# A change to a kernel

A Trainium2 kernel in raw Bass. Each change is traced through the code before it is run; then its result is given, and at the end why.

## The inputs

From the reference program:

~~~python
D_MODEL = 1024
BATCH = 1
SEQ = 256
DEPTH = 2
MIX_WIDTH = D_MODEL
DN_HEAD_DIM = 128
DN_WIDTH = D_MODEL // 2
DN_HEADS = DN_WIDTH // DN_HEAD_DIM
SB_HEAD_DIM = 64
SB_WIDTH = MIX_WIDTH - DN_WIDTH
SB_HEADS = SB_WIDTH // SB_HEAD_DIM
CONV_K = 4
CHUNK = 64
SB_BLOCK = 128
D_FF = 2816
N_EXPERTS = 8
TOP_K = 2
D_FF_EXPERT = 3584
N_DENSE = (DEPTH + 1) // 2
N_MOE = DEPTH // 2
EPS = 1e-6
IN_SPLITS = (DN_WIDTH, DN_WIDTH, DN_WIDTH, DN_WIDTH, DN_HEADS, DN_HEADS, SB_WIDTH, SB_WIDTH, SB_WIDTH)
P_IN = sum(IN_SPLITS)
kernel_name = "hybrid_deltanet_stickbreaking_moe"
_drawn_inputs = setup_inputs
def setup_inputs(seed: int = 0) -> dict:
    key = jax.random.key(seed)
    ks = jax.random.split(key, 19)
    def normal(k, shape, scale):
        return jax.random.normal(k, shape, jnp.float32) * scale
    def gain(k, shape):
        return 1.0 + 0.05 * jax.random.normal(k, shape, jnp.float32)
    x = normal(ks[0], (BATCH, SEQ, D_MODEL), 1.0)
    norm_mix_pre = gain(ks[1], (DEPTH, D_MODEL))
    norm_mix_post = gain(ks[2], (DEPTH, D_MODEL))
    norm_ffn_pre = gain(ks[3], (DEPTH, D_MODEL))
    norm_ffn_post = gain(ks[4], (DEPTH, D_MODEL))
    w_in = normal(ks[5], (DEPTH, D_MODEL, P_IN), D_MODEL ** -0.5)
    conv_w = normal(ks[6], (DEPTH, CONV_K, 3 * DN_WIDTH), CONV_K ** -0.5)
    dn_a_log = jnp.log(jax.random.uniform(ks[7], (DEPTH, DN_HEADS), jnp.float32, 1.0, 16.0))
    dt = jnp.exp(jax.random.uniform(ks[8], (DEPTH, DN_HEADS), jnp.float32, math.log(1e-3), math.log(1e-1)))
    dn_dt_bias = dt + jnp.log(-jnp.expm1(-dt))
    dn_norm_w = gain(ks[9], (DEPTH, DN_HEAD_DIM))
    sb_norm_w = gain(ks[10], (DEPTH, SB_HEAD_DIM))
    w_out = normal(ks[11], (DEPTH, MIX_WIDTH, D_MODEL), MIX_WIDTH ** -0.5)
    ffn_w_gate = normal(ks[12], (N_DENSE, D_MODEL, D_FF), D_MODEL ** -0.5)
    ffn_w_up = normal(ks[13], (N_DENSE, D_MODEL, D_FF), D_MODEL ** -0.5)
    ffn_w_down = normal(ks[14], (N_DENSE, D_FF, D_MODEL), D_FF ** -0.5)
    router_w = normal(ks[15], (N_MOE, D_MODEL, N_EXPERTS), D_MODEL ** -0.5)
    moe_w_gate = normal(ks[16], (N_MOE, N_EXPERTS, D_MODEL, D_FF_EXPERT), D_MODEL ** -0.5)
    moe_w_up = normal(ks[17], (N_MOE, N_EXPERTS, D_MODEL, D_FF_EXPERT), D_MODEL ** -0.5)
    moe_w_down = normal(ks[18], (N_MOE, N_EXPERTS, D_FF_EXPERT, D_MODEL), D_FF_EXPERT ** -0.5)
    return {"x": x, "norm_mix_pre": norm_mix_pre, "norm_mix_post": norm_mix_post,
            "norm_ffn_pre": norm_ffn_pre, "norm_ffn_post": norm_ffn_post, "w_in": w_in,
            "conv_w": conv_w, "dn_a_log": dn_a_log, "dn_dt_bias": dn_dt_bias, "dn_norm_w": dn_norm_w,
            "sb_norm_w": sb_norm_w, "w_out": w_out, "ffn_w_gate": ffn_w_gate, "ffn_w_up": ffn_w_up,
            "ffn_w_down": ffn_w_down, "router_w": router_w, "moe_w_gate": moe_w_gate,
            "moe_w_up": moe_w_up, "moe_w_down": moe_w_down}
def setup_inputs(seed=0):
    import zlib
    import numpy as np
    out = dict(_drawn_inputs(seed))
    spreads = {}
    factors = {}
    for name, (base, spread) in spreads.items():
        noise = np.random.default_rng([zlib.crc32(name.encode()), seed]).standard_normal(out[name].shape)
        drawn = base * np.exp(spread * noise) if base else spread * noise
        out[name] = __import__('jax').numpy.asarray(drawn.astype(out[name].dtype))
    for name, factor in factors.items():
        out[name] = (out[name] * factor).astype(out[name].dtype)
    return out
~~~

## The kernel

This version passes the check below. Parts that the changes do not touch are left out, as marked.

~~~python
from contextlib import ExitStack
import numpy as np
import concourse.bass as bass
from concourse import mybir
F32 = mybir.dt.float32
BF16 = mybir.dt.bfloat16
I32 = mybir.dt.int32
ALU = mybir.AluOpType
ACT = mybir.ActivationFunctionType
AX_X = mybir.AxisListType.X
P = 128
D = 1024
KD = D // P
T = 256
TT = T // P
DEPTH = 2
DN_H, DN_D = 4, 128
DN_W = DN_H * DN_D
SB_H, SB_D = 8, 64
NPR = TT * DN_H
D_FF = 2816
N_EXP = 8
FF_E = 3584
EPS = 1e-6
SLOTS = 88
ROUND_LIMITS = (SLOTS, 2 * SLOTS)
# ... lines 27 to 34 left out
MOE_AT = tuple(sum(MOE_TILES[:c]) for c in range(MOE_CH))
# ... lines 36 to 47 left out
UNIT = 2048
N_OWN = NSLOT * SLOT // UNIT
N_UNIT = N_OWN + 4
# ... lines 51 to 62 left out
UNITS = {u: n for n, u in enumerate(unit_queue())}
LAST_UNIT = {}
for _u, _n in UNITS.items():
    LAST_UNIT[_u[:3]] = _n
# ... lines 67 to 73 stand in the diff
C_TRI = C_UINC + P
C_SB = C_TRI + P
C_LVL = C_SB + 3 * P
C_IOTA = C_LVL + LEVELS * P
C_W8 = C_IOTA + SLOTS
# ... lines 79 to 81 left out
CONV_ROWS = DEPTH * CONV_K * CONV_T
# ... lines 83 to 99 left out
def build(nc, x_in, consts, norm_mix_pre, norm_mix_post, norm_ffn_pre, norm_ffn_post, w_in, conv_w,
          dn_a_log, dn_dt_bias, dn_norm_w, sb_norm_w, w_out, ffn_gate, ffn_up, ffn_down, router_w,
          moe_gate, moe_up, moe_down, out):
    with ExitStack() as ctx:
        def sb(name, cols, dt=F32):
            return ctx.enter_context(nc.sbuf_tensor(name, [P, cols], dt))
        def sem(name):
            return ctx.enter_context(nc.semaphore(name))
        ps = ctx.enter_context(nc.psum_tensor("ps", [P, 8, 512], F32))
        def bank(b, n=1):
            return ps[:, b:b + n, :].rearrange("p b c -> p (b c)")
# ... lines 111 to 118 left out
        late = sb("late", (N_UNIT - N_OWN) * UNIT + 512)
# ... lines 120 to 128 left out
        DR_sb = sb("DR_sb", NPR * P)
        LT_sb = sb("LT_sb", NPR * P)
        AT_sb = sb("AT_sb", NPR * P)
        X_sb = sb("X_sb", NPR * P)
        XT_sb = sb("XT_sb", NPR * P)
# ... lines 134 to 137 left out
        sbe = sb("sbe", 3 * P)
# ... lines 139 to 141 left out
        rounds_i = sb("rounds_i", 1, I32)
        def v3(t, a, lo=0, n=None):
            n = n or t.shape[1] - lo
            return t[:, lo:lo + n].rearrange("p (a b) -> p a b", a=a)
        ident = cst[:, C_ID:C_ID + P]
# ... lines 147 to 149 left out
        ustrict = cst[:, C_SB:C_SB + P]
        ones = cst[:, C_SB + P:C_SB + 2 * P]
        iota = cst[:, C_IOTA:C_IOTA + SLOTS]
        w8 = cst[:, C_W8:C_W8 + N_EXP]
        xv = v3(x_sb, TT)
        hv = v3(h_sb, TT)
        hT = v3(hT_sb, KD)
        mixT = hT
        def wT(h):
            return (wT01, DR_sb, wT45, wpost)[h // 2][:, h % 2 * 3 * P:(h % 2 + 1) * 3 * P]
        qk = qk_sb[:, :].rearrange("p (h k t) -> p h k t", h=DN_H, k=2)
        vT = v3(X_sb, DN_H)
        bv = v3(bv_sb, NPR)
        kend = v3(kend_sb, DN_H)
        sq_v, sk_v = v3(sbq, 4), v3(sbk, 4)
        DR, LT, AT, X, XT = (v3(t, NPR) for t in (DR_sb, LT_sb, AT_sb, X_sb, XT_sb))
        DF = XT
        diag_g, diag_b = LT, AT
        BT = v3(BM, NPR, 0, NPR * P)
        M1 = v3(BM, NPR, NPR * P, NPR * P // 2)
        squares = v3(BM, 8)
        Vn = v3(Vn_sb, NPR)
        S = v3(SR, DN_H, 0, DN_H * P)
        RH1 = v3(SR, DN_H, DN_H * P, DN_H * P)
        zm = v3(sbz, 2)
# ... lines 175 to 182 stand in the diff
        def cols(n):
            at[0] += n
            return small[:, at[0] - n:at[0]]
        ssx, rsx, ssum = cols(2 * TT), cols(TT), cols(TT)
        mhalf = cols(16)
        negA = cols(2 * DN_H)
        nsum, rn = cols(16), cols(16)
        ba = cols(16)
        aa, sabs, sln, spl, g_log = cols(8), cols(8), cols(8), cols(8), cols(8)
        eb, beta = cols(8), cols(8)
        gsum = cols(16)
        gdiff, egl, kcoef = cols(4), cols(4), cols(4)
# ... lines 195 to 204 stand in the diff
        ffn_sg = v3(AT_sb, 4)
        moe_y = h_sb
        moe_yv = v3(h_sb, TT)
        xgT = [v3(wpost, KD, 0, KD * SLOTS), v3(AT_sb, KD, TT * SLOTS, KD * SLOTS)]
# ... lines 209 to 215 stand in the diff
        y_tok = BM[0:SLOTS, D:2 * D]
        yT = v3(hT_sb, KD, 0, KD * SLOTS)
        ring_landed = [sem(f"ring_landed{i}") for i in range(NSLOT)]
        ring_used = sem("ring_used")
        unit_landed = [sem(f"unit_landed{i}") for i in range(N_UNIT)]
        unit_used = sem("unit_used")
        x_landed = [sem(f"x_landed{t}") for t in range(TT)]
        consts_landed, rows_landed, heads_landed, router_landed = (
            sem(n) for n in ("consts_landed", "rows_landed", "heads_landed", "router_landed"))
        wpost_landed, wpostf_landed, out_landed = (sem(n) for n in ("wpost_landed", "wpostf_landed", "out_landed"))
        params_ps, params_ready, half_ready, expA, negA_ready = (
            sem(n) for n in ("params_ps", "params_ready", "half_ready", "expA", "negA_ready"))
        ss_ready, rstd_mean, rstd_ready, h_dve, h_act = (
            sem(n) for n in ("ss_ready", "rstd_mean", "rstd_ready", "h_dve", "h_act"))
        hT_ps, hT_dve, hT_act = (sem(n) for n in ("hT_ps", "hT_dve", "hT_act"))
        proj_done, conv_base, conv_taps, conv_silu, qk_squares, z_gate, ba_copied, sb_copied = (
            sem(n) for n in ("proj_done", "conv_base", "conv_taps", "conv_silu", "qk_squares", "z_gate",
                             "ba_copied", "sb_copied"))
        norms_ps, norms_sum, norms_ready, v_ps, kT_ps = (
            sem(n) for n in ("norms_ps", "norms_sum", "norms_ready", "v_ps", "kT_ps"))
        gate_in, gate_exp, gates_ready, gcum_ps, gcum_ready, gexp_ready, coef_ready, bv_ready, kend_ready = (
            sem(n) for n in ("gate_in", "gate_exp", "gates_ready", "gcum_ps", "gcum_ready", "gexp_ready",
                             "coef_ready", "bv_ready", "kend_ready"))
        diag_ready, bc_ps, decay_in, decay_exp, decay_ready, betadecay_ready, kk_ps, LT_ready, AT_ready = (
            sem(n) for n in ("diag_ready", "bc_ps", "decay_in", "decay_exp", "decay_ready",
                             "betadecay_ready", "kk_ps", "LT_ready", "AT_ready"))
        BT_ready, M1_ps, M1_ready, XM_ps, XTM_ps, X_ready, XT_ready = (
            sem(n) for n in ("BT_ready", "M1_ps", "M1_ready", "XM_ps", "XTM_ps", "X_ready", "XT_ready"))
        vnew_ps, vnew_ready, state_ps, state_ready, ks_ps, rhs1_ready, dno_ps = (
            sem(n) for n in ("vnew_ps", "vnew_ready", "state_ps", "state_ready", "ks_ps", "rhs1_ready", "dno_ps"))
        dn_out, dn_rstd_in, dn_rstd, mixed_dn = (sem(n) for n in ("dn_out", "dn_rstd_in", "dn_rstd", "mixed_dn"))
        sbz_ps, sbz_ready, sb_soft, sb_softplus, sb_keep, sbc_ps, sb_expo, sb_weight, sb_wmask, sbo_ps = (
            sem(n) for n in ("sbz_ps", "sbz_ready", "sb_soft", "sb_softplus", "sb_keep", "sbc_ps", "sb_expo",
                             "sb_weight", "sb_wmask", "sbo_ps"))
        sb_sq, sb_ss, sb_rstd_in, sb_rstd, mixed_sb = (
            sem(n) for n in ("sb_sq", "sb_ss", "sb_rstd_in", "sb_rstd", "mixed_sb"))
# ... lines 252 to 270 stand in the diff
            return ap.unsqueeze(1).broadcast_to([ap.shape[0], n, ap.shape[1]])
        def slot_of(n):
            return ring[:, (n % NSLOT) * SLOT:(n % NSLOT + 1) * SLOT]
# ... lines 274 to 281 left out
        def unit_of(n):
# ... lines 283 to 287 left out
            if i < 10:
                return late[:, (i - 6) * UNIT:(i - 5) * UNIT]
# ... lines 290 to 302 left out
        def per_round(r, n, a_round):
            return r * a_round + n
# ... lines 305 to 322 left out
        def half(h):
            return slice(h * 512, (h + 1) * 512)
# ... lines 325 to 332 left out
        def _(sp_):
# ... lines 334 to 345 left out
            def load_rows(n, ranges, src):
                free_slot(n)
                dst = in_cols(n, sum(b - a for a, b in ranges))
                src = src.rearrange("(k p) c -> p k c", p=P)
# ... lines 350 to 390 left out
            def moe_loads(r, first):
                for (kind, e, c, j), n in UNITS.items():
# ... lines 393 to 396 left out
                    if kind == "d":
                        lo = (MOE_AT[c] + 2 * j) * P
                        dst = down_unit(n)
                        src = moe_down[0, e][lo:lo + 2 * P, :].rearrange("(i p) d -> p i d", p=P)
                    else:
                        f = slice(MOE_AT[c] * P, (MOE_AT[c] + MOE_TILES[c]) * P)
                        ks = gate_ks(c, j)
                        dst = gate_unit(n, c)
                        src = (moe_gate if kind == "g" else moe_up)[0, e][ks.start * P:ks.stop * P, f]\
# ... lines 406 to 409 left out
            rounds = sp_.value_load(rounds_i[0:1, 0:1], min_val=1, max_val=3)
# ... lines 411 to 418 left out
        def _(pe):
            mm = nc.tensor.matmul
# ... lines 421 to 485 left out
            def sb_cumsum(L, h):
# ... lines 487 to 489 left out
                mm(o[:, P:2 * P], ones, sp[:, h % 2, 2 * P:3 * P], start=False, stop=True,
                   skip_group_check=True).then_inc(sbc_ps, 1)
# ... lines 492 to 696 left out
            def dense_ffn():
                n_mt = D_FF // P
                def gate_up(mt, tiles=None, parts=(0, 1)):
                    c, i = FIRST_FFN + mt // 2, mt % 2
                    chunk_landed(pe, c)
                    g, u, _ = gate_up_down(c)
                    if mt >= 4:
                        pe.wait_ge(hid_ready, mt - 3)
                    for which in parts:
                        w = (g, u)[which]
                        for t in (None,) if tiles is None else tiles:
                            lo, hi = (0, T) if t is None else (t * P, (t + 1) * P)
# ... lines 709 to 726 left out
                def last_downs():
                    for t in range(TT):
                        for mt in range(n_mt - 4, n_mt):
# ... lines 730 to 732 left out
                            for half in range(2):
                                if t == 1 and mt == n_mt - 1 and half == 1:
                                    transpose_h(2, 0)
                                ins = mm(bank(4 + 2 * t + half), ffn_hid[:, mt % 4, t * P:(t + 1) * P],
                                         d[:, mt % 2, half * 512:(half + 1) * 512],
# ... lines 738 to 754 left out
            rw = v3(routw, KD)
            for t in range(TT):
                if t:
# ... lines 758 to 788 stand in the diff
                pe.wait_ge(xg_ready, per_round(r, 2 * (e + 1), 2 * N_EXP))
                for t in range(TT):
                    ins = mm(bank(6)[0:SLOTS, t * P:(t + 1) * P], onehot[e % 2][:, t, :], ident_bf, start=True, stop=True)
                ins.then_inc(ohT_ps, 1)
            def landed(r, n):
                pe.wait_ge(unit_landed[n % N_UNIT], per_round(r, 16 * (n // N_UNIT + 1), 16 * ROUND_UNITS // N_UNIT))
            def m_in(r, kind, e, c):
                q = MOE_CH * e + c
                if kind == "g" and c == 0:
                    pe.wait_ge(xg_ready, per_round(r, 2 * (e + 1), 2 * N_EXP))
                if q:
                    pe.wait_ge(msg_ready if kind == "g" else mhid_ready, per_round(r, q, N_CHUNK))
                b = 0 if kind == "g" else 2
                for j in range(MOE_TILES[c] // 2):
# ... lines 803 to 805 left out
                    for i, k in enumerate(gate_ks(c, j)):
                        for m in range(MOE_TILES[c]):
                            o = bank(b + m // 4)[:, m % 4 * SLOTS:(m % 4 + 1) * SLOTS]
                            for lo in (0, P // 2):
                                ins = mm(o[lo:lo + P // 2, :], w[:, i, m * P + lo:m * P + lo + P // 2],
                                         xgT[e % 2][:, k, :], start=(k == 0 and m % 4 == 0), stop=(k == KD - 1),
                                         skip_group_check=True)
                    ins.then_inc(unit_used, 1)
            def m_down(r, e, c):
# ... lines 815 to 818 left out
                for j in range(MOE_TILES[c] // 2):
# ... lines 820 to 822 left out
                    for i in range(2):
                        first, last = c == 0 and j == 0 and i == 0, c == MOE_CH - 1 and j == MOE_TILES[c] // 2 - 1 and i == 1
                        for m in range(KD):
                            o = bank(4 + m // 4)[:, m % 4 * SLOTS:(m % 4 + 1) * SLOTS]
                            for lo in (0, P // 2):
                                ins = mm(o[lo:lo + P // 2, :], d[:, i, m * P + lo:m * P + lo + P // 2],
                                         moe_hid[:, 2 * j + i, :], start=(first and m % 4 == 0), stop=last,
                                         skip_group_check=True)
                    ins.then_inc(unit_used, 1)
            def y_transposes(r, e):
                pe.wait_ge(yT_act, per_round(r, e + 1, N_EXP))
                pe.wait_ge(yT_dve, per_round(r, e + 1, N_EXP))
                if e < N_EXP - 1:
                    pe.wait_ge(ohT_ready, per_round(r, e + 2, N_EXP))
                for m in range(KD):
                    ins = nc.tensor.transpose(bank(6 + m // 4)[0:SLOTS, m % 4 * P:(m % 4 + 1) * P], yT[:, m, :], ident)
                ins.then_inc(yT_ps, 1)
            def scatter(r, e, t):
                if t == 0:
                    pe.wait_ge(ohT_ready, per_round(r, e + 1, N_EXP))
                    pe.wait_ge(y_act, per_round(r, e + 1, N_EXP))
                    pe.wait_ge(y_dve, per_round(r, e + 1, N_EXP))
                elif e < N_EXP - 1:
                    pe.wait_ge(moe_acc[0], per_round(r, e + 1, N_EXP))
                for half in range(2):
# ... lines 848 to 857 stand in the diff
                        m_down(r, e - 1, MOE_CH - 1)
                    else:
                        onehot_transposes(r, 0)
# ... lines 861 to 871 left out
                    if e < N_EXP - 1:
                        gather(r, e + 1)
# ... lines 874 to 880 left out
                m_down(r, N_EXP - 1, MOE_CH - 1)
                y_transposes(r, N_EXP - 1)
                for t in range(TT):
# ... lines 884 to 889 stand in the diff
            nc.scalar.preload_act_table_set("natural_log_exp_and_others")
            act.dma_start(cst[:, 0:P], consts[:, 0:P]).then_inc(ident_landed, 16)
# ... lines 892 to 895 left out
            def pre_squares(u, t):
                for hf in range(2):
                    if u == 0:
# ... lines 899 to 905 stand in the diff
                A(hv[:, t, half(1)], xv[:, t, half(1)], ACT.Copy, scale=rsx[:, t:t + 1]).then_inc(h_act, 1)
            def hT_tiles(u, row, t):
# ... lines 908 to 910 left out
                for k in range(4, KD):
                    A(hT[:, k, t * P:(t + 1) * P], bank(2 * t + 1)[:, (k - 4) * P:(k - 3) * P], ACT.Copy,
                      scale=prm[:, CONV_ROWS + row + k:CONV_ROWS + row + k + 1]).then_inc(hT_act, 1)
            def post_squares(u, wait, src, t):
                wait(act, t)
# ... lines 916 to 929 stand in the diff
                return (qk[:, m, 1, :] if m < 4 else qk[:, m - 4, 0, :] if m < 8 else vT[:, m - 8, :])
            def mixer(L):
                if L == 0:
# ... lines 933 to 937 left out
                    A(negA, headp[:, 0:2 * DN_H], ACT.Exp).then_inc(expA, 1)
# ... lines 939 to 942 left out
                A(sabs, aa, ACT.Abs).then_inc(gate_exp, 1)
                A(eb, ba.rearrange("p (t c) -> p t c", t=TT)[:, :, 0:4], ACT.Exp, scale=-1.0).then_inc(gate_exp, 1)
                act.wait_ge(gate_exp, 4 * L + 1)
                A(sln, sabs, ACT.Exp, scale=-1.0).then_inc(gate_exp, 1)
                act.wait_ge(gate_exp, 4 * L + 3)
                A(sabs, sln, ACT.Ln, bias=1.0).then_inc(gate_exp, 1)
                def conv_first(m):
                    act.wait_ge(*step_sem(L, m + 1))
                    w3 = L * CONV_K * CONV_T + 3 * CONV_T + m
                    A(conv_dst(m), bank(step_bank(m + 1))[:, 0:T], ACT.Copy, scale=prm[:, w3:w3 + 1])\
# ... lines 953 to 976 left out
                def sb_copy(n):
                    kind, i = STEPS[n][0], STEPS[n][1]
                    act.wait_ge(*step_sem(L, n))
                    if kind == "sv":
                        dst, src = hv[:, i, DN_W:D], bank(step_bank(n))
                    else:
                        dst, src = (sq_v if kind == "sq" else sk_v)[:, i, :], bank(step_bank(n))[:, 0:T]
# ... lines 984 to 1023 left out
                A(Vn[:, 4:8, :], bank(0).rearrange("p (a b) -> p a b", a=4), ACT.Copy).then_inc(vnew_ready, 1)
                for t in range(TT):
                    act.wait_ge(sbo_ps, 2 * L + t + 1)
                    A((sbz, sbp)[t][:, 0:512], bank(6 + t), ACT.Square).then_inc(sb_sq, 1)
                for n, k, t, b in ((1, 4, 0, 4), (2, 4, 1, 6), (4, 0, 1, 3)):
                    act.wait_ge(mixT_ps, 4 * L + n)
                    col = CONV_ROWS + (R_SB if k else R_DN) + L
                    A(mixT[:, k:k + 4, t * P:(t + 1) * P], bank(b).rearrange("p (a b) -> p a b", a=4), ACT.Copy,
                      scale=prm[:, col:col + 1]).then_inc(mixT_act, 1)
# ... lines 1033 to 1035 left out
            def dense_ffn():
                for mt in range(D_FF // P):
                    act.wait_ge(gu_ps, mt + 1)
                    if mt >= 4:
                        act.wait_ge(hid_ready, mt - 3)
                    A(ffn_sg[:, mt % 4, :], bank(mt % 4)[:, 0:T], ACT.Silu).then_inc(sg_ready, 1)
                post_then_pre(1, ffn_through, R_MIX + KD)
# ... lines 1043 to 1062 stand in the diff
                act.wait_ge(ohT_ps, per_round(r, e + 1, N_EXP))
                A(onehotT[e % 2], bank(6)[0:SLOTS, 0:T], ACT.Copy).then_inc(ohT_ready, 1)
            def yT_copy(r, e):
                act.wait_ge(unit_used, per_round(r, LAST_UNIT["d", e, MOE_CH - 1] + 1, ROUND_UNITS))
                A(yT[:, 0:4, :], bank(4)[:, 0:4 * SLOTS].rearrange("p (a b) -> p a b", a=4), ACT.Copy).then_inc(yT_act, 1)
            def y_copy(r, e):
                act.wait_ge(yT_ps, per_round(r, e + 1, N_EXP))
                A(y_tok[:, 0:512], bank(6)[0:SLOTS, :], ACT.Copy).then_inc(y_act, 1)
            def m_silu(r, e, c):
                q = MOE_CH * e + c
                act.wait_ge(unit_used, per_round(r, LAST_UNIT["g", e, c] + 1, ROUND_UNITS))
                if q:
                    act.wait_ge(mhid_ready, per_round(r, q, N_CHUNK))
                A(by_bank(moe_sg, c), tiles_of(0, c), ACT.Silu).then_inc(msg_ready, 1)
            with act.Fori(0, rounds) as r:
# ... lines 1078 to 1091 left out
            for t in range(TT):
                post_squares(3, lambda eng, t: eng.wait_ge(moe_acc[t], rounds * N_EXP),
                             lambda t, hf: moe_yv[:, t, half(hf)], t)
        @block.vector
        def _(dve):
            V = nc.vector
            def normalise(u, t):
                dve.wait_ge(rstd_ready, TT * u + t + 1)
                V.tensor_scalar(hv[:, t, half(0)], xv[:, t, half(0)], rsx[:, t:t + 1], None, ALU.mult)\
                    .then_inc(h_dve, 1)
            def hT_tiles(u, row, t):
                dve.wait_ge(hT_ps, 2 * (TT * u + t) + 1)
                V.tensor_tensor(hT[:, 0:4, t * P:(t + 1) * P], bank(2 * t).rearrange("p (a b) -> p a b", a=4),
                                bcl(prm[:, CONV_ROWS + row:CONV_ROWS + row + 4], P), ALU.mult).then_inc(hT_dve, 1)
            def post_weight(u, through, source, w, t):
                through(dve, t)
# ... lines 1108 to 1120 stand in the diff
                    post_weight(u, through, bank_half, w, t)
                    residual(u, t)
                    normalise(u + 1, t)
                    hT_tiles(u + 1, row, t)
            def bank_half(t, hf):
                return bank(4 + 2 * t + hf)
# ... lines 1127 to 1340 left out
            def step(*independent):
                for ins in independent:
                    n[0] += 1
                    ins.then_inc(route_step, 1)
# ... lines 1345 to 1393 stand in the diff
                    V.tensor_tensor(xgT[e % 2][:, 4 * b:4 * b + 4, :],
                                    bank(6 + b)[:, 0:4 * SLOTS].rearrange("p (a b) -> p a b", a=4),
                                    bcl(wffn[:, 4 * b:4 * b + 4], SLOTS), ALU.mult).then_inc(xg_ready, 1)
            def yT_copy(r, e):
                dve.wait_ge(unit_used, per_round(r, LAST_UNIT["d", e, MOE_CH - 1] + 1, ROUND_UNITS))
                V.tensor_copy(yT[:, 4:8, :], bank(5)[:, 0:4 * SLOTS].rearrange("p (a b) -> p a b", a=4)).then_inc(yT_dve, 1)
            def y_copy(r, e):
# ... lines 1401 to 1413 stand in the diff
            def m_hidden(r, e, c):
                q = MOE_CH * e + c
                dve.wait_ge(unit_used, per_round(r, LAST_UNIT["u", e, c] + 1, ROUND_UNITS))
# ... lines 1417 to 1423 stand in the diff
                        yT_copy(r, e - 1)
                    m_hidden(r, e, 0)
# ... lines 1426 to 1433 stand in the diff
                    m_hidden(r, e, 2)
                    m_hidden(r, e, 3)
# ... lines 1436 to 1443 stand in the diff
                residual(3, t)
        @block.gpsimd
        def _(pool):
            G = nc.gpsimd
# ... lines 1448 to 1451 left out
            G.memset(mhalf, -0.5).then_inc(half_ready, 1)
            pool.wait_ge(half_ready, 1)
            def rsqrt(dst, src, scale, mid, done, n_mid):
                G.tensor_scalar(src, src, scale, EPS, ALU.mult, ALU.add).then_inc(mid, 1)
                pool.wait_ge(mid, n_mid)
                G.tensor_tensor(dst, src, mhalf[:, 0:src.shape[1]], ALU.pow).then_inc(done, 1)
            def row_rstd(n, t, parts, mid, done):
                pool.wait_ge(parts, 2 * n - 1)
                G.tensor_scalar(ssum[:, t:t + 1], ssx[:, 2 * t:2 * t + 1], EPS, None, ALU.add).then_inc(mid, 1)
                pool.wait_ge(parts, 2 * n)
                pool.wait_ge(mid, 2 * n - 1)
                G.tensor_tensor(ssum[:, t:t + 1], ssum[:, t:t + 1], ssx[:, 2 * t + 1:2 * t + 2], ALU.add)\
                    .then_inc(mid, 1)
                pool.wait_ge(mid, 2 * n)
                G.tensor_tensor(rsx[:, t:t + 1], ssum[:, t:t + 1], mhalf[:, 0:1], ALU.pow).then_inc(done, 1)
            def pre_rstd(u, t):
                row_rstd(TT * u + t + 1, t, ss_ready, rstd_mean, rstd_ready)
            def post_rstd_of(u, t):
                row_rstd(TT * u + t + 1, t, post_ss, post_mean, post_rstd)
            def post_then_pre(u):
# ... lines 1472 to 1477 stand in the diff
                        pre_rstd(0, t)
                    pool.dma_start(v3(routw, KD), router_w[0].rearrange("(k p) e -> p k e", p=P))\
                        .then_inc(router_landed, 16)
                pool.wait_ge(gcum_ready, L + 1)
                G.tensor_tensor(diag_g, bcm(ident, NPR), bcl(gsum[:, 0:8], P), ALU.mult).then_inc(diag_ready, 1)
                pool.wait_ge(decay_exp, L + 1)
                G.tensor_tensor(DR, DR, bcm(uinc, NPR), ALU.mult).then_inc(decay_ready, 1)
                for m in range(8):
                    pool.wait_ge(conv_silu, CONV_T * L + m + 1)
                    src = qk[:, m, 1, :] if m < 4 else qk[:, m - 4, 0, :]
                    if m == 0:
                        pool.wait_ge(params_ps, 1)
                    G.tensor_tensor(squares[:, m, :], src, src, ALU.mult).then_inc(qk_squares, 1)
                pool.wait_ge(norms_sum, L + 1)
                G.tensor_tensor(rn, nsum, mhalf, ALU.pow).then_inc(norms_ready, 1)
                pool.wait_ge(gates_ready, 5 * (L + 1))
                G.tensor_tensor(diag_b, bcm(ident, NPR), bcl(br, P), ALU.mult).then_inc(diag_ready, 1)
                pool.wait_ge(decay_ready, 2 * L + 1)
                pool.wait_ge(norms_ready, L + 1)
                G.tensor_tensor(DR, DR, bcl(rk, P), ALU.mult).then_inc(decay_ready, 1)
# ... lines 1498 to 1531 left out
                pool.dma_start(wpost[:, :], norm_mix_post[L].partition_broadcast(P)).then_inc(wpost_landed, 16)
                pool.wait_ge(dn_rstd_in, 3 * L + 1)
                G.tensor_scalar(dss, dss, 1.0 / DN_D, EPS, ALU.mult, ALU.add).then_inc(dn_rstd, 1)
# ... lines 1535 to 1555 stand in the diff
_INS = ["x", "norm_mix_pre", "norm_mix_post", "norm_ffn_pre", "norm_ffn_post", "w_in", "conv_w", "dn_a_log",
        "dn_dt_bias", "dn_norm_w", "sb_norm_w", "w_out", "ffn_w_gate", "ffn_w_up", "ffn_w_down", "router_w",
        "moe_w_gate", "moe_w_up", "moe_w_down"]
def constants():
# ... lines 1560 to 1570 left out
    c[:, C_IOTA:C_IOTA + SLOTS] = np.arange(SLOTS)
# ... lines 1572 to 1588 left out
~~~

## The check

Each version is built for the chip and then run in the instruction-level simulator with its race detector on. The run must end, and the outputs must be finite and agree with the reference within bounds. A version can fail by a data race, a semaphore race, a deadlock, NaN or inf, wrong values, a read of memory that it has not written, or a refusal by the build. The simulator fills memory that was never written with NaN and refuses most reads of bytes that still belong to an earlier tile.

## Change 1, to the kernel above

~~~diff
--- before.py
+++ after.py
@@ -67,7 +67,8 @@
 ROUND_UNITS = len(UNITS)
 assert ROUND_UNITS % N_UNIT == 0
 N_STEPS = 25
-ROUTE_GD = 15
+ROUTE_GD = 8
+RANK_UP = 1000.0
 LEVELS = 7
 C_ID = 0
 C_UINC = C_ID + P
@@ -175,8 +176,9 @@
         sp = v3(sbp, 2)
         dn_o = v3(LT_sb, TT)
         dn_sq = v3(AT_sb, TT)
-        post_tmp = (DR_sb, LT_sb)
-        act_junk = (XT_sb[:, :], X_sb[:, :])
+        late4 = v3(late, 4, 0, 4 * D)
+        post_tmp = ((DR_sb, LT_sb),) * 3 + ((late4[:, 0, :], late4[:, 1, :]),)
+        act_junk = ((XT_sb[:, :], X_sb[:, :]),) * 3 + ((late4[:, 2, :], late4[:, 3, :]),)
         rows = BM
         wpost_ffn = sbq[:, :]
         at = [0]
@@ -195,10 +197,10 @@
         eg, scoef, coefq, br = cols(8), cols(4), cols(8), cols(8)
         dss, drs = cols(8), cols(8)
         sss, srs = cols(16), cols(16)
-        lg, sel1, sel2, lg2, cand, sel, gate, rank = (cols(16) for _ in range(8))
-        m1, m2, mx, ge, gd, g1, g2 = (cols(2) for _ in range(7))
+        cand1, sel1, sel2, top, cand2, gate, rank = (cols(16) for _ in range(7))
+        small_bf = cols(8).bitcast(BF16)
+        mx1, mx2, ge, gd, g1, g2 = (cols(2) for _ in range(6))
         cmax, cgt, ctwo = cols(1), cols(1), cols(1)
-        cur_rank, cur_gate = cols(2 * TT), cols(2 * TT)
         assert at[0] <= 416
         rk, rq = rn[:, 0:8], rn[:, 8:16]
         ffn_hid = v3(LT_sb, 4)
@@ -209,7 +211,8 @@
         onehot = [v3(AT_sb[:, :].bitcast(BF16), TT, j * TT * SLOTS, TT * SLOTS) for j in range(2)]
         h_part = [v3(b[:, :].bitcast(BF16), TT) for b in (DR_sb, SR, XT_sb)]
         h_rest = v3(BM, TT)
-        ident_bf = sbe[:, 0:P // 2].bitcast(BF16)
+        ident_bf, ustrict_bf, ones_bf = (sbe[:, i * P // 2:(i + 1) * P // 2].bitcast(BF16) for i in range(3))
+        sel_bf = small_bf[:, 0:16]
         onehotT = [X_sb[0:SLOTS, j * T:(j + 1) * T] for j in range(2)]
         moe_sg = v3(BM, 8, 0, 8 * SLOTS)
         moe_hid = v3(LT_sb, 8, 0, 8 * SLOTS)
@@ -252,19 +255,22 @@
         mixT_ps, mixT_dve, mixT_act = (sem(n) for n in ("mixT_ps", "mixT_dve", "mixT_act"))
         out_t0, ffn_t0, ident_landed = (sem(n) for n in ("out_t0", "ffn_t0", "ident_landed"))
         ba_landed, q01_landed = (sem(n) for n in ("ba_landed", "q01_landed"))
-        part_ready, rest_ready, ident_ready = (sem(n) for n in ("part_ready", "rest_ready", "ident_ready"))
+        part_ready, rest_ready, ident_ready, iota_ready = (
+            sem(n) for n in ("part_ready", "rest_ready", "ident_ready", "iota_ready"))
         post_ss, post_mean, post_rstd, post_w, x_ready = (
             sem(n) for n in ("post_ss", "post_mean", "post_rstd", "post_w", "x_ready"))
         gu_ps, sg_ready, hid_ready, down_done = (sem(n) for n in ("gu_ps", "sg_ready", "hid_ready", "down_done"))
         router_ps, route_step, route_exp, sel_ready, rank_ps, rounds_ready, moe_zero = (
             sem(n) for n in ("router_ps", "route_step", "route_exp", "sel_ready", "rank_ps", "rounds_ready",
                              "moe_zero"))
-        cur_ready, onehot_ready, gather_ps, xg_ready, ohT_ps, ohT_ready = (
-            sem(n) for n in ("cur_ready", "onehot_ready", "gather_ps", "xg_ready", "ohT_ps", "ohT_ready"))
+        onehot_ready, gather_ps, xg_ready, ohT_ps, ohT_ready = (
+            sem(n) for n in ("onehot_ready", "gather_ps", "xg_ready", "ohT_ps", "ohT_ready"))
         msg_ready, mhid_ready, y_act, y_dve, scatter_ps = (
             sem(n) for n in ("msg_ready", "mhid_ready", "y_act", "y_dve", "scatter_ps"))
         yT_act, yT_dve, yT_ps = (sem(n) for n in ("yT_act", "yT_dve", "yT_ps"))
         moe_acc = [sem(f"moe_acc{t}") for t in range(TT)]
+        REST_AT = {(0, 1): 1, (0, 2): 2, (1, 1): 3, (1, 2): 4}
+        PART_AT = {(0, 0): 1, (0, 1): 2, (1, 0): 3, (0, 2): 4, (1, 1): 5, (1, 2): 6}
         def bcl(ap, n):
             return ap.unsqueeze(2).broadcast_to([ap.shape[0], ap.shape[1], n])
         def bcm(ap, n):
@@ -758,31 +764,45 @@
                     transpose_h(3, 1)
                 for k in range(KD):
                     hT_wait(3, t, k)
-                    ins = mm(bank(4)[:, t * 8:(t + 1) * 8], hT[:, k, t * P:(t + 1) * P], rw[:, k, :],
-                             start=(k == 0), stop=(k == KD - 1))
+                    for lo in (0, P // 2):
+                        ins = mm(bank(4)[lo:lo + P // 2, t * 8:(t + 1) * 8],
+                                 hT[:, k, t * P + lo:t * P + lo + P // 2], rw[:, k, :],
+                                 start=(k == 0), stop=(k == KD - 1), skip_group_check=True)
             ins.then_inc(router_ps, 1)
-            pe.wait_ge(sel_ready, 1)
+            pe.wait_ge(ident_ready, 3)
+            pe.wait_ge(sel_ready, TT)
             r5 = bank(5)
-            mm(r5[:, 0:8], ustrict, sel[:, 0:8], start=True, stop=True)
-            mm(r5[:, 8:16], ustrict, sel[:, 8:16], start=True, stop=False)
-            mm(r5[:, 8:16], ones, sel[:, 0:8], start=False, stop=True)
-            mm(r5[:, 16:24], ones, sel[:, 0:8], start=True, stop=False)
-            mm(r5[:, 16:24], ones, sel[:, 8:16], start=False, stop=True).then_inc(rank_ps, 1)
-            pe.wait_ge(rounds_ready, 1)
-            rounds = pe.value_load(rounds_i[0:1, 0:1], min_val=1, max_val=3)
+            mm(r5[:, 0:8], ustrict_bf, sel_bf[:, 0:8], start=True, stop=True)
+            mm(r5[:, 8:16], ustrict_bf, sel_bf[:, 8:16], start=True, stop=False)
+            mm(r5[:, 8:16], ones_bf, sel_bf[:, 0:8], start=False, stop=True)
+            mm(r5[:, 16:24], ones_bf, sel_bf[:, 0:8], start=True, stop=False)
+            mm(r5[:, 16:24], ones_bf, sel_bf[:, 8:16], start=False, stop=True).then_inc(rank_ps, 1)
+            def gather_part(j, k, t, n, start, stop):
+                return mm(bank(6 + k // 4)[:, (k % 4) * SLOTS:(k % 4 + 1) * SLOTS],
+                          h_part[n][:, t, k * P:(k + 1) * P], onehot[j][:, t, :],
+                          start=start, stop=stop, skip_group_check=True)
+            def first_gather():
+                pe.wait_ge(onehot_ready, TT)
+                for t, n in ((0, 0), (0, 1), (0, 2), (1, 0), (1, 1)):
+                    pe.wait_ge(part_ready, PART_AT[t, n])
+                    for k in range(KD):
+                        gather_part(0, k, t, n, t == 0 and n == 0 and k % 4 == 0, False)
+                for b in range(2):
+                    pe.wait_ge(part_ready, PART_AT[1, 2] + b)
+                    for k in range(4 * b, 4 * b + 4):
+                        ins = gather_part(0, k, 1, 2, False, True)
+                    ins.then_inc(gather_ps, 1)
             def gather(r, e):
                 j = e % 2
                 pe.wait_ge(onehot_ready, per_round(r, TT * (e + 1), TT * N_EXP))
-                if e >= 2:
+                if 2 <= e < N_EXP:
                     pe.wait_ge(moe_acc[1], per_round(r, e - 1, N_EXP))
                 elif e == 1:
                     pe.wait_ge(ohT_ready, per_round(r, 1, N_EXP))
                 for k in range(KD):
                     for t in range(TT):
-                        for n, part in enumerate(h_part):
-                            ins = mm(bank(6 + k // 4)[:, (k % 4) * SLOTS:(k % 4 + 1) * SLOTS],
-                                     part[:, t, k * P:(k + 1) * P], onehot[j][:, t, :],
-                                     start=(t == 0 and n == 0), stop=(t == 1 and n == 2))
+                        for n in range(3):
+                            ins = gather_part(j, k, t, n, t == 0 and n == 0, t == 1 and n == 2)
                     if k % 4 == 3:
                         ins.then_inc(gather_ps, 1)
             def onehot_transposes(r, e):
@@ -848,10 +868,10 @@
                     ins = mm(bank(scatter_bank(e, t) + half), onehotT[e % 2][:, t * P:(t + 1) * P],
                              y_tok[:, half * 512:(half + 1) * 512], start=True, stop=True)
                 ins.then_inc(scatter_ps, 1)
-            pe.wait_ge(part_ready, 3 * TT)
-            pe.wait_ge(ident_ready, 1)
+            first_gather()
+            pe.wait_ge(rounds_ready, 1)
+            rounds = pe.value_load(rounds_i[0:1, 0:1], min_val=1, max_val=3)
             with pe.Fori(0, rounds) as r:
-                gather(r, 0)
                 for e in range(N_EXP):
                     m_in(r, "g", e, 0)
                     if e:
@@ -884,6 +904,7 @@
                     scatter(r, N_EXP - 1, t)
                 for t in range(TT):
                     pe.wait_ge(moe_acc[t], per_round(r, N_EXP, N_EXP))
+                gather(r, N_EXP)
         @block.scalar
         def _(act):
             A = nc.scalar.activation
@@ -899,7 +920,7 @@
                         act.wait_ge(x_landed[t], 16)
                     else:
                         act.wait_ge(x_ready, 2 * (TT * (u - 1) + t) + hf + 1)
-                    A(act_junk[t][:, half(hf)], xv[:, t, half(hf)], ACT.Square, scale=D ** -0.5,
+                    A(act_junk[0][t][:, half(hf)], xv[:, t, half(hf)], ACT.Square, scale=D ** -0.5,
                       accum_out=ssx[:, 2 * t + hf:2 * t + hf + 1]).then_inc(ss_ready, 1)
             def normalise(u, t):
                 act.wait_ge(rstd_ready, TT * u + t + 1)
@@ -916,14 +937,28 @@
                 for hf in range(2):
                     if hf and u < 3:
                         act.wait_ge(post_w, 2 * (TT * u + t) + 1)
-                    A(act_junk[t][:, half(hf)], src(t, hf), ACT.Square, scale=D ** -0.5,
+                    A(act_junk[u][t][:, half(hf)], src(t, hf), ACT.Square, scale=D ** -0.5,
                       accum_out=ssx[:, 2 * t + hf:2 * t + hf + 1]).then_inc(post_ss, 1)
             def post_then_pre(u, wait, row):
                 for t in range(TT):
                     post_squares(u, wait, bank_half, t)
+                    if u == 2 and t:
+                        split(0, 1)
                     pre_squares(u + 1, t)
                     normalise(u + 1, t)
+                    if u == 2:
+                        split(t, 0)
                     hT_tiles(u + 1, row, t)
+            def split(t, n):
+                if n:
+                    act.wait_ge(rest_ready, REST_AT[t, n])
+                else:
+                    act.wait_ge(h_dve, TT * 3 + t + 1)
+                    act.wait_ge(h_act, TT * 3 + t + 1)
+                A(h_part[n][:, t, :], h_rest[:, t, :] if n else hv[:, t, :], ACT.Copy).then_inc(part_ready, 1)
+            def last_split(hf):
+                act.wait_ge(rest_ready, REST_AT[1, 2] + hf)
+                A(h_part[2][:, 1, half(hf)], h_rest[:, 1, half(hf)], ACT.Copy).then_inc(part_ready, 1)
             def bank_half(t, hf):
                 return bank(4 + 2 * t + hf)
             def conv_dst(m):
@@ -1043,20 +1078,12 @@
             mixer(0)
             dense_ffn()
             mixer(1)
-            def split(n, t):
-                if n:
-                    act.wait_ge(rest_ready, TT * (n - 1) + t + 1)
-                else:
-                    act.wait_ge(h_dve, TT * 3 + t + 1)
-                    act.wait_ge(h_act, TT * 3 + t + 1)
-                A(h_part[n][:, t, :], h_rest[:, t, :] if n else hv[:, t, :], ACT.Copy).then_inc(part_ready, 1)
-            for n in range(2):
-                for t in range(TT):
-                    split(n, t)
+            split(0, 2)
+            split(1, 1)
             act.wait_ge(route_step, ROUTE_GD)
             A(ge, gd, ACT.Exp).then_inc(route_exp, 1)
-            for t in range(TT):
-                split(2, t)
+            for hf in range(2):
+                last_split(hf)
             act.wait_ge(rounds_ready, 1)
             rounds = act.value_load(rounds_i[0:1, 0:1], min_val=1, max_val=3)
             def onehotT_copy(r, e):
@@ -1108,13 +1135,13 @@
                 for n, hf in enumerate((1, 0)):
                     if n and u < 3:
                         dve.wait_ge(post_ss, 2 * (TT * u + t) + 1)
-                    V.tensor_tensor(post_tmp[t][:, half(hf)], source(t, hf), w[:, half(hf)], ALU.mult)\
+                    V.tensor_tensor(post_tmp[u][t][:, half(hf)], source(t, hf), w[:, half(hf)], ALU.mult)\
                         .then_inc(post_w, 1)
             def residual(u, t):
                 dve.wait_ge(post_rstd, TT * u + t + 1)
                 dve.wait_ge(post_w, 2 * (TT * u + t + 1))
                 for hf in range(2):
-                    V.scalar_tensor_tensor(xv[:, t, half(hf)], post_tmp[t][:, half(hf)], rsx[:, t:t + 1],
+                    V.scalar_tensor_tensor(xv[:, t, half(hf)], post_tmp[u][t][:, half(hf)], rsx[:, t:t + 1],
                                            xv[:, t, half(hf)], ALU.mult, ALU.add).then_inc(x_ready, 1)
             def post_then_pre(u, through, w, row):
                 for t in range(TT):
@@ -1345,49 +1372,51 @@
                 dve.wait_ge(route_step, n[0])
             def tv(ap):
                 return ap.rearrange("p (t e) -> p t e", t=TT)
-            def first_max(src, best, chosen):
-                step(V.tensor_reduce(best, tv(src), AX_X, ALU.max))
-                step(V.tensor_tensor(tv(cand), tv(src), bcl(best, N_EXP), ALU.is_equal))
-                step(V.tensor_tensor(tv(cand), tv(cand), bcm(w8, TT), ALU.mult))
-                step(V.tensor_reduce(mx, tv(cand), AX_X, ALU.max))
-                step(V.tensor_tensor(tv(chosen), tv(cand), bcl(mx, N_EXP), ALU.is_equal))
+            def of(ap, t):
+                return ap[:, t * N_EXP:(t + 1) * N_EXP]
+            lgp = bank(4)[:, 0:2 * N_EXP]
             dve.wait_ge(router_ps, 1)
-            step(V.tensor_copy(lg, bank(4)[:, 0:16]))
-            step(V.tensor_reduce(m1, tv(lg), AX_X, ALU.max))
-            first_max(lg, m1, sel1)
-            step(V.scalar_tensor_tensor(lg2, sel1, -3.0e38, lg, ALU.mult, ALU.add))
-            step(V.tensor_reduce(m2, tv(lg2), AX_X, ALU.max))
-            first_max(lg2, m2, sel2)
-            V.tensor_tensor(sel, sel1, sel2, ALU.add).then_inc(sel_ready, 1)
-            step(V.tensor_tensor(gd, m2, m1, ALU.subtract))
+            step(*(V.max(of(top, t), of(lgp, t)) for t in range(TT)))
+            step(*(V.scalar_tensor_tensor(of(c, t), of(lgp, t), top[:, t * N_EXP + i:t * N_EXP + i + 1], w8,
+                                          ALU.is_equal, ALU.mult)
+                   for i, c in enumerate((cand1, cand2)) for t in range(TT)))
+            step(V.tensor_reduce(mx1, tv(cand1), AX_X, ALU.max),
+                 V.tensor_tensor(gd, top.rearrange("p (t e) -> p t e", t=TT)[:, :, 1:2].rearrange("p t e -> p (t e)"),
+                                 top.rearrange("p (t e) -> p t e", t=TT)[:, :, 0:1].rearrange("p t e -> p (t e)"),
+                                 ALU.subtract))
             assert n[0] == ROUTE_GD
-            dve.wait_ge(sel_ready, 1)
+            step(*(V.scalar_tensor_tensor(of(cand2, t), of(cand1, t), mx1[:, t:t + 1], of(cand2, t),
+                                          ALU.is_lt, ALU.mult) for t in range(TT)),
+                 *(V.tensor_scalar(of(sel1, t), of(cand1, t), mx1[:, t:t + 1], None, ALU.is_equal) for t in range(TT)))
+            step(V.tensor_reduce(mx2, tv(cand2), AX_X, ALU.max))
+            for t in range(TT):
+                V.scalar_tensor_tensor(of(sel_bf, t), of(cand2, t), mx2[:, t:t + 1], of(sel1, t),
+                                       ALU.is_equal, ALU.add).then_inc(sel_ready, 1)
+            dve.wait_ge(sel_ready, TT)
+            dve.wait_ge(rank_ps, 1)
+            step(V.scalar_tensor_tensor(rank, bank(5)[:, 0:16], RANK_UP, sel_bf, ALU.add, ALU.mult))
+            def hot(e):
+                j = e % 2
+                for t in range(TT):
+                    V.tensor_scalar(onehot[j][:, t, :], iota, rank[:, t * N_EXP + e:t * N_EXP + e + 1], None,
+                                    ALU.is_equal).then_inc(onehot_ready, 1)
+            dve.wait_ge(iota_ready, 1)
+            hot(0)
+            step(V.tensor_reduce(cmax, bank(5)[:, 16:24], AX_X, ALU.max))
+            step(V.tensor_scalar(cgt, cmax, float(ROUND_LIMITS[0]), None, ALU.is_gt),
+                 V.tensor_scalar(ctwo, cmax, float(ROUND_LIMITS[1]), 1.0, ALU.is_gt, ALU.add))
+            V.tensor_tensor(rounds_i[:, :], cgt, ctwo, ALU.add).then_inc(rounds_ready, 1)
+            dve.wait_ge(rounds_ready, 1)
+            rounds = dve.value_load(rounds_i[0:1, 0:1], min_val=1, max_val=3)
             dve.wait_ge(route_exp, 1)
             step(V.tensor_scalar(g1, ge, 1.0, None, ALU.add))
-            step(V.reciprocal(g1, g1))
+            step(V.reciprocal(g1, g1),
+                 *(V.tensor_scalar(of(sel2, t), of(cand2, t), mx2[:, t:t + 1], None, ALU.is_equal) for t in range(TT)))
             step(V.tensor_tensor(g2, g1, ge, ALU.mult))
             step(V.tensor_tensor(tv(sel1), tv(sel1), bcl(g1, N_EXP), ALU.mult),
                  V.tensor_tensor(tv(sel2), tv(sel2), bcl(g2, N_EXP), ALU.mult))
             step(V.tensor_tensor(gate, sel1, sel2, ALU.add))
-            dve.wait_ge(rank_ps, 1)
-            step(V.tensor_reduce(cmax, bank(5)[:, 16:24], AX_X, ALU.max),
-                 V.scalar_tensor_tensor(rank, bank(5)[:, 0:16], 1000.0, sel, ALU.add, ALU.mult))
-            step(V.tensor_scalar(cgt, cmax, float(ROUND_LIMITS[0]), None, ALU.is_gt),
-                 V.tensor_scalar(ctwo, cmax, float(ROUND_LIMITS[1]), 1.0, ALU.is_gt, ALU.add),
-                 V.tensor_scalar(rank, rank, -1000.0, None, ALU.add))
-            V.tensor_tensor(rounds_i[:, :], cgt, ctwo, ALU.add).then_inc(rounds_ready, 1)
-            dve.wait_ge(rounds_ready, 1)
-            rounds = dve.value_load(rounds_i[0:1, 0:1], min_val=1, max_val=3)
             wffn = prm[:, CONV_ROWS + R_FFN + KD:CONV_ROWS + R_FFN + 2 * KD]
-            def choose(r, e):
-                j = e % 2
-                cr, cg = cur_rank[:, j * TT:(j + 1) * TT], cur_gate[:, j * TT:(j + 1) * TT]
-                V.tensor_copy(cr, tv(rank)[:, :, e:e + 1].rearrange("p t e -> p (t e)")).then_inc(cur_ready, 1)
-                V.tensor_copy(cg, tv(gate)[:, :, e:e + 1].rearrange("p t e -> p (t e)")).then_inc(cur_ready, 1)
-                dve.wait_ge(cur_ready, per_round(r, 2 * (e + 1), 2 * N_EXP))
-                for t in range(TT):
-                    V.tensor_scalar(onehot[j][:, t, :], iota, cr[:, t:t + 1], None, ALU.is_equal)\
-                        .then_inc(onehot_ready, 1)
             def gathered(r, e):
                 for b in range(2):
                     dve.wait_ge(gather_ps, per_round(r, 2 * e + b + 1, 2 * N_EXP))
@@ -1401,13 +1430,12 @@
                 dve.wait_ge(yT_ps, per_round(r, e + 1, N_EXP))
                 V.tensor_copy(y_tok[:, 512:D], bank(7)[0:SLOTS, :]).then_inc(y_dve, 1)
             def accumulate(r, e):
-                j = e % 2
                 if e == 0:
                     dve.wait_ge(moe_zero, 1)
                 for t in range(TT):
                     dve.wait_ge(scatter_ps, per_round(r, TT * e + t + 1, TT * N_EXP))
                     V.scalar_tensor_tensor(moe_yv[:, t, :], bank(scatter_bank(e, t), 2),
-                                           cur_gate[:, j * TT + t:j * TT + t + 1], moe_yv[:, t, :],
+                                           gate[:, t * N_EXP + e:t * N_EXP + e + 1], moe_yv[:, t, :],
                                            ALU.mult, ALU.add).then_inc(moe_acc[t], 1)
                 for t in range(TT):
                     dve.wait_ge(moe_acc[t], per_round(r, e + 1, N_EXP))
@@ -1417,7 +1445,6 @@
                 dve.wait_ge(msg_ready, per_round(r, q + 1, N_CHUNK))
                 V.tensor_tensor(by_bank(moe_hid, c), by_bank(moe_sg, c), tiles_of(2, c), ALU.mult).then_inc(mhid_ready, 1)
             with dve.Fori(0, rounds) as r:
-                choose(r, 0)
                 gathered(r, 0)
                 for e in range(N_EXP):
                     if e:
@@ -1426,8 +1453,10 @@
                     if e:
                         y_copy(r, e - 1)
                         accumulate(r, e - 1)
-                    if e < N_EXP - 1:
-                        choose(r, e + 1)
+                    if e == N_EXP - 1:
+                        V.tensor_scalar(rank, rank, -float(SLOTS), None, ALU.add).then_inc(route_step, 1)
+                        dve.wait_ge(route_step, r + (n[0] + 1))
+                    hot((e + 1) % N_EXP)
                     m_hidden(r, e, 1)
                     if e < N_EXP - 1:
                         gathered(r, e + 1)
@@ -1436,8 +1465,6 @@
                 yT_copy(r, N_EXP - 1)
                 y_copy(r, N_EXP - 1)
                 accumulate(r, N_EXP - 1)
-                V.tensor_scalar(rank, rank, -float(SLOTS), None, ALU.add).then_inc(route_step, 1)
-                dve.wait_ge(route_step, r + (n[0] + 1))
             dve.wait_ge(wpostf_landed, 32)
             for t in range(TT):
                 post_weight(3, lambda eng, t: None, lambda t, hf: moe_yv[:, t, half(hf)], wpost_ffn, t)
@@ -1472,6 +1499,19 @@
                 for t in range(TT):
                     post_rstd_of(u, t)
                     pre_rstd(u + 1, t)
+                    if u == 2 and t == 0:
+                        rest(0, 1)
+            def rest(t, n):
+                pool.wait_ge(part_ready, PART_AT[t, n - 1])
+                if n > 1:
+                    pool.wait_ge(rest_ready, REST_AT[t, n - 1])
+                G.tensor_tensor(h_rest[:, t, :], h_rest[:, t, :] if n > 1 else hv[:, t, :], h_part[n - 1][:, t, :],
+                                ALU.subtract).then_inc(rest_ready, 1)
+            def last_rest(hf):
+                pool.wait_ge(part_ready, PART_AT[1, 1])
+                pool.wait_ge(rest_ready, REST_AT[1, 1])
+                G.tensor_tensor(h_rest[:, 1, half(hf)], h_rest[:, 1, half(hf)], h_part[1][:, 1, half(hf)],
+                                ALU.subtract).then_inc(rest_ready, 1)
             def mixer(L):
                 if L == 0:
                     for t in range(TT):
@@ -1535,21 +1575,23 @@
                 pool.wait_ge(dn_rstd, 2 * L + 1)
                 G.tensor_tensor(drs, dss, mhalf[:, 0:8], ALU.pow).then_inc(dn_rstd, 1)
                 pool.wait_ge(sbz_ps, SB_H * (L + 1))
+                if L == 1:
+                    for dst, src in ((ident_bf, ident), (ustrict_bf, ustrict), (ones_bf, ones)):
+                        G.tensor_copy(dst, src).then_inc(ident_ready, 1)
+                    G.tensor_scalar(iota, iota, RANK_UP, None, ALU.add).then_inc(iota_ready, 1)
                 pool.dma_start(wpost_ffn, norm_ffn_post[L].partition_broadcast(P)).then_inc(wpostf_landed, 16)
                 post_then_pre(2 * L)
             mixer(0)
             post_then_pre(1)
             mixer(1)
-            G.tensor_copy(ident_bf, ident).then_inc(ident_ready, 1)
-            for n in range(2):
-                for t in range(TT):
-                    pool.wait_ge(part_ready, TT * n + t + 1)
-                    if n:
-                        pool.wait_ge(rest_ready, t + 1)
-                    G.tensor_tensor(h_rest[:, t, :], h_rest[:, t, :] if n else hv[:, t, :], h_part[n][:, t, :],
-                                    ALU.subtract).then_inc(rest_ready, 1)
+            pool.wait_ge(h_dve, TT * 4)
+            rest(0, 2)
+            rest(1, 1)
+            pool.wait_ge(sel_ready, TT)
+            for hf in range(2):
+                last_rest(hf)
             pool.wait_ge(hT_ps, 2 * TT * 4)
-            pool.wait_ge(rest_ready, 2 * TT)
+            pool.wait_ge(rest_ready, REST_AT[1, 2] + 1)
             G.memset(moe_y[:, :], 0.0).then_inc(moe_zero, 1)
             for t in range(TT):
                 post_rstd_of(3, t)
~~~

### Trace

1. Hunks in order.
- Constants: `ROUTE_GD = 8`, new `RANK_UP = 1000.0`.
- `post_tmp`/`act_junk` become indexed by u; the u=3 entries lie in `late` columns 0–4095.
- Small columns: `cand1`, `cand2`, `top`, `small_bf`, `mx1`, `mx2` replace the old set; `cur_rank`/`cur_gate` go.
- `sbe` now holds `ident_bf`, `ustrict_bf`, `ones_bf`.
- Semaphores: `iota_ready` added, `cur_ready` removed; tables `REST_AT`, `PART_AT` added.
- PE: router matmul split in 64-column halves; bf16 rank matmuls; `first_gather` before the loop; next round's gather at the loop's end.
- ACT: `split` moved partly into `post_then_pre`; `last_split`.
- DVE: top-2 through `V.max`; `hot` replaces `choose`; the rank decrement moves to e=7.
- Pool: `rest`, `last_rest`, and the bf16 copies plus the iota shift inside `mixer(1)`.

2. Does `ROUTE_GD` match? Two `V.max` give 2, four candidate operations give 6, `mx1` and `gd` give 8. The assertion holds and ACT reads `gd` at `route_step` 8. Each `step` waits before the next, and members of one step touch separate outputs: the fourth writes `cand2` and `sel1` from `cand1`, `mx1` and, in place, `cand2`. No member reads what another writes.

3. Is the top-2 right? `top` holds 8 sorted values per token tile, from 8 inputs. Without a tie, `cand1` is nonzero at one column; `cand1 < mx1` is true elsewhere and keeps `cand2`. With a tie, `cand1 == cand2`, the factor removes the chosen column, and `mx2` takes the next weight. `sel_bf` is 0 or 1, exact in bf16. Each instruction has one PSUM tensor (`lgp` or bank 5), as the PSUM page of the Trainium skill allows; scalars are [P,1] fp32. `cols(8)` bitcast gives 16 bf16 columns. The small total falls from 153 to 135 in this group, so 416 still holds.

4. Are ranks right under the shift? Selected gives 1000+rank, unselected 0; iota becomes 1000–1087. After one round: selected minus 88, unselected −88, still no match. Rank 90 becomes 1002 and hits slot 2. All exact in fp32. DVE waits `iota_ready` 1 before `hot(0)`.

5. Rank matmuls: PE waits `ident_ready` 3 and `sel_ready` 2. Column groups in bank 5 finish one after another, so a later start clears only finished groups. The router halves write partitions 0–63 and 64–127: different quadrants, independent zero regions by the PSUM page.

6. Could the copies into `sbe` in `mixer(1)` hit a live stick-breaking buffer? The printed wait, `pool.wait_ge(sbz_ps, SB_H * (L + 1))`, only says that z of head 7 was computed; ACT could still be filling `sbe`. The uses of `sbe` are left out. However, Pool earlier issues `pool.dma_start(wpost[:, :], ...)`, and `wT(h)` places the weights of heads 6 and 7 in `wpost`. That DMA must already follow PE's reads of wT(7) in the passing version, since it overwrites those bytes. wT(7) is the last product of head 7's elementwise chain. The copies are later in Pool's program, so they inherit that order, provided `sbe` is an intermediate of that chain. The guarding wait lies in unseen lines; nothing printed contradicts it.

7. `part_ready` counts on ACT: split(0,0) 1, split(0,1) 2, split(1,0) 3, split(0,2) 4, split(1,1) 5, halves 6 and 7. `PART_AT` agrees, with (1,2)=6 and +b=7. Pool: rest(0,1) 1, rest(0,2) 2, rest(1,1) 3, halves 4 and 5. `REST_AT` agrees.

8. Do these waits cycle? At t=1 ACT waits `rest_ready` 1, which Pool gives after `pre_rstd(3,0)` and `part_ready` 1, from ACT's t=0 trip. Pool then goes to `post_rstd_of(2,1)`, fed by ACT's `post_squares(2,1)`, issued before that split. `last_rest` waits `sel_ready`, which needs only the router and DVE; ACT's wait on `route_step` 8 likewise. No cycle.

9. Early splits against live buffers: split(0,0) writes DR_sb columns 0–511. DR_sb is `post_tmp[2][0]`, read by `residual(2,0)`; split waits `h_dve` 7, issued after `x_ready`, squares and rstd. Tile t=1 uses LT_sb. split(0,1) writes SR, whose state readers belong to the finished mixer. split(0,2) writes XT_sb, ACT's junk for t=0; `rest_ready` 2 follows Pool's wait on those squares. In-place `rest(0,2)` waits `part_ready` 2, so split(0,1) has read `h_rest`. The memset of `moe_y` waits all transposes and `rest_ready` 5; part 1 and 3 were waited in `rest`, so the ACT reads of hv are covered.

10. `first_gather`: start only at k=0 and k=4 of (0,0); those clear the banks' bits, and k=1–3, 5–7 overwrite on clear bits at disjoint columns, then later parts accumulate. It ends at `gather_ps` 2. Banks 6 and 7 were last read by `post_squares`/`post_weight` of t=1, ahead of the router chain that yields `onehot_ready`.

11. Loop counts. `onehot_ready`: 2 before, then 16 a round. gather(r,1) waits 16r+4; gather(r,7) waits 16r+16, reached by e=6; gather(r,8) waits 16r+18, reached by hot(0) at e=7. `gather_ps`: 2 before, 16 a round; next round's gathered(0) waits 16(r+1)+1, supplied by gather(r,8). Counts match for rounds 0, 1, 2.

12. One-hot reuse: `hot(e+1)` overwrites the buffer of e−1; `accumulate(r, e-1)` just before it waits `scatter_ps`, which follows gather and transposes of e−1. At e=0 the previous round's accumulate(7) covers it. At e=7 rank is decremented after hot(7) ran at e=6; the wait is r+n+1, and hot(0) reads afterwards. Removing `cur_gate` is safe: `gate` is finished by its `step` and never changes.

13. gather(r,8) and banks 6/7: scatter(7) waited `y_act`, `y_dve`, and PE waits both `moe_acc`. In round r+1, m_in waits `xg_ready` 16(r+1)+2, so onehot_transposes into bank 6 follow gathered(0).

14. In the last round this gather still reads DR_sb, SR, XT_sb and AT_sb while the tail runs. The u=3 scratch is in `late`, so nothing overlaps. `late`'s expert units were all read by PE before scatter(7), and DVE and ACT write after `moe_acc`. Whether SP prefetches beyond the last round is in left-out lines; the printed units are per round.

15. Weighing: no fault was found. The riskiest new access is Pool's write of `ident_bf` into `sbe` during `mixer(1)`, closed by the earlier `pool.dma_start(wpost[:, :], ...)` that must already follow head 7. Should that order not cover `sbe`, a data race would come first. The forecast is a pass.

Verdict before the run: it passes the check (chance of passing: 82 in 100).

### Result

The version passed the check. It also gave the right result on a Trainium2 chip.

## Why change 1 passed

A near version failed with a data race:

~~~text
RaceCondition: Single-core race (core 0)
WRITE(late) without proper synchronization with prior op WRITE(late) that updates unit_landed7 to 16, but this WRITE only waited on unit_landed7 >= 0. The prior op is SDMA packets on HWDGE queue of SP (qSPDynamicHW) engines 0,1,2,3,4,5,6,7,8,9,10,11,12,13,14,15 (#97 on engine 0).
Prior Instruction I-180 :  SP DMACopy out=[dt.float32@late_set+2048:[[8704, 128], [1024, 2], [1, 1024]]] in=[dt.float32@in_moe_w_up_set+2752512:[[3584, 128], [458752, 2], [1, 1024]]] queue=qSPDynamicHW mode=Copy oob_is_err=True cce_op=AluOpType.bypass single_packet=False ant_dge_precooked=True  update:S[unit_landed7]+=16
[cut]
~~~

From that version to this one:

~~~diff
--- before.py
+++ after.py
@@ -921,5 +921,5 @@
                     else:
                         act.wait_ge(x_ready, 2 * (TT * (u - 1) + t) + hf + 1)
-                    A(act_junk[u][t][:, half(hf)], xv[:, t, half(hf)], ACT.Square, scale=D ** -0.5,
+                    A(act_junk[0][t][:, half(hf)], xv[:, t, half(hf)], ACT.Square, scale=D ** -0.5,
                       accum_out=ssx[:, 2 * t + hf:2 * t + hf + 1]).then_inc(ss_ready, 1)
             def normalise(u, t):
~~~

The easiest place to break is the scratch in `late`. `act_junk[3]` is `late4[:, 2, :]` and `late4[:, 3, :]`, columns 2048–4095. By `late[:, (i - 6) * UNIT:(i - 5) * UNIT]` these are the columns of expert unit 7, prefetched before the expert loop.

`pre_squares(3, t)` runs inside `post_then_pre(2, ...)`, before routing. It is kept out of `late` by `act_junk[0][t][:, half(hf)]`, which selects `XT_sb` or `X_sb`. Only `post_squares(3, ...)` indexes entry 3, after `eng.wait_ge(moe_acc[t], rounds * N_EXP)`; DVE's `post_tmp[3]` writes follow `accumulate`'s `moe_acc` waits. By then PE has waited for the units to land and has read them.

The near version differs only in `act_junk[u]`, so u = 3 squared into those columns early. Its message names SP instruction I-180, a `moe_w_up` load at `late_set+2048` updating `unit_landed7`, and a later WRITE that waited only on `unit_landed7 >= 0`. The second writer is cut off, but the two versions differ only in the output of ACT's Square in `pre_squares`, and only `pre_squares(3, ...)` puts that output in `late`, so it is that Square.

The deciding rule, from message and code: a write over a DMA's destination must be ordered after the DMA's landing. The DMA page agrees that only the full 16 means that all data landed. The near version on a chip: not run.

The trace in hindsight. The forecast was right. Step 14 decided it, holding that DVE and ACT write `late` "after `moe_acc`". That is true, but the step never quotes `act_junk[0]`, the line that makes it so for `pre_squares(3, t)`.

Step 1 is false in "`post_tmp`/`act_junk` become indexed by u": in `pre_squares` the index is the constant 0, and with u the version races. Recounted and correct: `PART_AT` 1–6 with the last half at 7, `REST_AT` 1–4 with the last half at 5, 16 `onehot_ready` and 16 `gather_ps` a round, 153 to 135 small columns.

Steps 6 and 15 rest on left-out lines for `sbe`, step 14 on left-out lines for prefetch; the pass shows no race in either on this run.

To carry over. When scratch moves into a buffer that DMAs prefetch into, list every user of the scratch by its call index and check that each one's first write comes after the loads have landed and been read, unless the loads wait for that user to finish.
